# A change to a kernel

A Trainium2 kernel in Tile. Each change is traced through the code before it is run; then its result is given, and at the end why.

## The inputs

From the reference program:

~~~python
D_MODEL = 1024
BATCH = 1
SEQ = 1024
DEPTH = 1
CTX_LEN = 256
GRID_W = 64
MLA_HEADS = 8
NOPE_DIM = 64
ROPE_DIM = 32
V_DIM = 64
QK_DIM = NOPE_DIM + ROPE_DIM
Q_LORA = 256
KV_LORA = 128
MLA_WIDTH = MLA_HEADS * V_DIM
F_GROUPS = 4
F_GROUP_DIM = 128
F_WIDTH = F_GROUPS * F_GROUP_DIM
D_MIX = MLA_WIDTH + F_WIDTH
IN_SPLITS = (Q_LORA, KV_LORA, ROPE_DIM, MLA_WIDTH, F_WIDTH, F_WIDTH)
D_IN = sum(IN_SPLITS)
ROPE_BASE = 10000.0
Q_BLOCK = 128
LN_EPS = 1e-6
DEEPNORM_ALPHA = (2.0 * DEPTH) ** 0.25
DEEPNORM_BETA = (8.0 * DEPTH) ** -0.25
kernel_name = "hybrid_mla_fnet_prefix_block"
_drawn_inputs = setup_inputs
def setup_inputs(seed: int = 0) -> dict:
    key = jax.random.key(seed)
    ks = jax.random.split(key, 20)
    f32 = jnp.float32
    nrm = lambda k, shape, s: jax.random.normal(k, shape, f32) * s
    return {
        "x": nrm(ks[0], (BATCH, SEQ, D_MODEL), 1.0),
        "c": nrm(ks[1], (BATCH, D_MODEL), 1.0),
        "ctx": nrm(ks[2], (BATCH, CTX_LEN, D_MODEL), 1.0),
        "c_ctx": nrm(ks[3], (D_MODEL,), 1.0),
        "w_ada": nrm(ks[4], (DEPTH, D_MODEL, 3 * D_MODEL), 0.5 * D_MODEL ** -0.5),
        "b_ada": nrm(ks[5], (DEPTH, 3 * D_MODEL), 0.02),
        "w_in": nrm(ks[6], (DEPTH, D_MODEL, D_IN), D_MODEL ** -0.5),
        "b_in": nrm(ks[7], (DEPTH, D_IN), 0.02),
        "q_norm_g": 1.0 + nrm(ks[8], (DEPTH, Q_LORA), 0.02),
        "w_q_up": nrm(ks[9], (DEPTH, Q_LORA, MLA_HEADS * QK_DIM), Q_LORA ** -0.5),
        "kv_norm_g": 1.0 + nrm(ks[10], (DEPTH, KV_LORA), 0.02),
        "w_kv_up": nrm(ks[11], (DEPTH, KV_LORA, MLA_HEADS * (NOPE_DIM + V_DIM)), KV_LORA ** -0.5),
        "w_fourier": nrm(ks[12], (DEPTH, F_WIDTH, F_WIDTH), F_WIDTH ** -0.5),
        "b_fourier": nrm(ks[13], (DEPTH, F_WIDTH), 0.02),
        "w_out": nrm(ks[14], (DEPTH, D_MIX, D_MODEL), DEEPNORM_BETA * D_MIX ** -0.5),
        "b_out": nrm(ks[15], (DEPTH, D_MODEL), 0.02),
        "post_ln_g": 1.0 + nrm(ks[16], (DEPTH, D_MODEL), 0.02),
        "post_ln_b": nrm(ks[17], (DEPTH, D_MODEL), 0.02),
    }
def setup_inputs(seed=0):
    import zlib
    import numpy as np
    out = dict(_drawn_inputs(seed))
    spreads = {}
    factors = {'ctx': 8.0,
     'c_ctx': 8.0,
     'b_ada': 8.0,
     'b_in': 8.0,
     'q_norm_g': 8.0,
     'w_q_up': 8.0,
     'kv_norm_g': 8.0,
     'w_kv_up': 3.114,
     'b_fourier': 64.0,
     'b_out': 22.193,
     'post_ln_g': 7.963,
     'post_ln_b': 8.226}
    for name, (base, spread) in spreads.items():
        noise = np.random.default_rng([zlib.crc32(name.encode()), seed]).standard_normal(out[name].shape)
        drawn = base * np.exp(spread * noise) if base else spread * noise
        out[name] = __import__('jax').numpy.asarray(drawn.astype(out[name].dtype))
    for name, factor in factors.items():
        out[name] = (out[name] * factor).astype(out[name].dtype)
    return out
~~~

## The kernel

This version passes the check below. Parts that the changes do not touch are left out, as marked.

~~~python
import math
from contextlib import ExitStack
import numpy as np
import concourse.bass as bass
import concourse.tile as tile
from concourse import mybir
from concourse.masks import make_identity
from concourse._compat import with_exitstack
F32 = mybir.dt.float32
F32R = mybir.dt.float32r
F16 = mybir.dt.float16
I32 = mybir.dt.int32
AF = mybir.ActivationFunctionType
ALU = mybir.AluOpType
AX = mybir.AxisListType
ET = mybir.EngineType
PSUM = bass.MemoryType.PSUM
P = 128
D = 1024
T = 1024
TC = 256
HEADS = 8
QK = 96
EPS = 1e-6
ALPHA = 2.0 ** 0.25
SCALE = 1.0 / math.sqrt(QK)
NU4 = int('30')
PVT = '1' == '1'
RP = '0' == '1'
MAN = 'PVAGS'
ON_PE = set()
KCUT = ((0, 1, 2, 3), (4, 5, 6, 7), (8, 9))
SEQ = "h0' s S0b f ga S0a P0 S1a P1 S1c S0c m0 l0' gv S1b c0 x1' h1' t0 Ra m1 Rv x0 c1 t1 l1' f ga gv".split()
PVL = eval('[[0,1,2,3,4],[5,6,7,8,9]]')
TABP = eval('(("to", 0),)')
HI_CUTS = (((0, 1280, 'a'),), ((0, 1280, 'a'),))
LO_CUTS = (((0, 1280, 'p'),), ((0, 1280, 'p'),))
RBE = 'p'
GME = 'p'
SEQ2 = "h0' S0b f ga S0a E P0 S1a P1 S1c S0c m0 l0' gv S1b c0 x1' h1' t0 Ra m1 Rv x0 c1 t1 l1' f ga gv s s E s s E s s E".split()
NSEQ2 = int('30')
NLAST = int('28')
HI_LAST = HI_CUTS
LO_LAST = LO_CUTS
INSIDE = ((4, 18, 20, True), (5, 28, 31, False), (6, 29, 31, False), (7, 30, 31, False), (0, 31, 32, False), (1, 32, 32, False))
NHI = int('8')
EB = int('3')
FT = eval("{'k': [0, 0, 1], 'q': [1, 2], 'r': 4, 'p': [5, 5], 'v': [11, 14, 15, 16, 17], 'g': 29}")
ETB = int('3')
LAG = int('2')
EHB = int('3')
BP = False
BQ = {"0": False, "1": True, "v": "v"}['0']
BV = False
BACC = {'dynamic_dma_scratch_size': int('1024')}
LIFT = 15.0 * math.log(2.0)
@with_exitstack
def tile_hybrid_block(ctx: ExitStack, tc: tile.TileContext, a, out, dbg=None):
    nc = tc.nc
    const = ctx.enter_context(tc.tile_pool(name="const", bufs=1))
    big = ctx.enter_context(tc.tile_pool(name="big", bufs=NU4))
    small = ctx.enter_context(tc.tile_pool(name="small", bufs=2))
    def u4(shape, dt, name):
        return big.tile(shape, dt, tag="u4", name=name)
    def u5(shape, dt, name):
        return pools["e"].tile(shape, dt, tag="E", name=name, bufs=EB)
    pools = {}
    def tr(name):
        return pools["tr"].tile([P, 512], F32, tag="tr", name=name)
    def split(hi, lo, src, eng=None):
        nc.gpsimd.tensor_scalar(out=hi, in0=src, scalar1=1.0, scalar2=0.0, op0=ALU.mult, op1=ALU.add)
        (eng or nc.vector).tensor_tensor(out=lo, in0=src, in1=hi.bitcast(F32), op=ALU.subtract)
    rest = []
    def hi_v(hi, lo, src):
        nc.vector.tensor_scalar(out=hi, in0=src, scalar1=1.0, scalar2=0.0, op0=ALU.mult, op1=ALU.add)
        rest.append((hi, lo, src))
    def lo_v():
        hi, lo, src = rest.pop()
        nc.vector.tensor_tensor(out=lo, in0=src, in1=hi.bitcast(F32), op=ALU.subtract)
    def value(hi):
        return hi.bitcast(F32) if hi.dtype == F32R else hi
    def split_ps(hi, lo, ps, scale=None):
        if scale is None:
            nc.scalar.activation(out=hi, in_=ps, func=AF.Copy)
            nc.vector.tensor_tensor(out=lo, in0=ps, in1=value(hi), op=ALU.subtract)
        else:
            nc.scalar.activation(out=hi, in_=ps, func=AF.Copy, scale=scale)
            nc.vector.scalar_tensor_tensor(out=lo, in0=ps, scalar=scale, in1=value(hi),
                                           op0=ALU.mult, op1=ALU.subtract)
    def rsqrt(y, v, n):
        hv = small.tile([P, n], F32, tag="rs_v", name="rs_v")
        t = small.tile([P, n], F32, tag="rs_t", name="rs_t")
        nc.scalar.activation(out=t, in_=v, func=AF.Sqrt, bias=eps)
        nc.vector.tensor_scalar(out=hv, in0=v, scalar1=EPS, scalar2=-0.5, op0=ALU.add, op1=ALU.mult)
        nc.vector.reciprocal(out=y, in_=t)
        if n == 1:
            nc.vector.scalar_tensor_tensor(out=t, in0=y, scalar=hv, in1=y, op0=ALU.mult, op1=ALU.mult)
        else:
            nc.vector.tensor_tensor(out=t, in0=y, in1=y, op=ALU.mult)
            nc.vector.tensor_tensor(out=t, in0=t, in1=hv, op=ALU.mult)
        nc.vector.scalar_tensor_tensor(out=y, in0=t, scalar=1.5, in1=y, op0=ALU.add, op1=ALU.mult)
    def ln_stats(mv, xt):
        st = small.tile([P, 2, 6], F32, tag="bn", name="bn")
        for i in range(2):
            nc.vector.bn_stats(out=st[:, i, :], in_=xt[:, i * 512:(i + 1) * 512])
        nc.vector.bn_aggr(out=mv, in_=st)
    def dump(name, ap):
        if dbg is not None and name in dbg:
            nc.sync.dma_start(out=dbg[name], in_=ap)
    def mm3(ps, pairs, start=True):
        n = len(pairs)
        for i, (sh, sl, mh, ml) in enumerate(pairs):
            nc.tensor.matmul(ps, lhsT=sh, rhs=mh, start=(start and i == 0), stop=False)
            nc.tensor.matmul(ps, lhsT=sh, rhs=ml, start=False, stop=False)
            nc.tensor.matmul(ps, lhsT=sl, rhs=mh, start=False, stop=(i == n - 1))
    cols = const.tile([P, 51], F32, name="cols")
    nc.sync.dma_start(out=cols, in_=a["cols"])
    cc, bada, bfm, qg, kg, bfo = (cols[:, c0:c1] for c0, c1 in ((0, 16), (16, 32), (32, 44), (44, 46), (46, 47), (47, 51)))
    lift = const.tile([P, 1], F32, name="lift")
    nc.vector.memset(lift, LIFT)
    eps = const.tile([P, 1], F32, name="eps")
    nc.vector.memset(eps, EPS)
    ident = const.tile([P, P], F32, name="ident")
    make_identity(nc, ident)
    sel4 = const.tile([P, 4], F32, name="sel4")
    nc.vector.tensor_tensor(out=sel4[:, 0:2], in0=ident[:, 0:2], in1=ident[:, 32:34], op=ALU.add)
    nc.vector.tensor_tensor(out=sel4[:, 2:4], in0=ident[:, 64:66], in1=ident[:, 96:98], op=ALU.add)
    tr_ctx, ps_ctx, start_ctx = ExitStack(), ExitStack(), ExitStack()
    pools["tr"] = tr_ctx.enter_context(tc.tile_pool(name="ps_tr", bufs=3, space=PSUM, reuse_waits="tile"))
    pools["mm"] = ps_ctx.enter_context(tc.tile_pool(name="ps_mm", bufs=5, space=PSUM, reuse_waits="tile"))
    init = start_ctx.enter_context(tc.tile_pool(name="init", bufs=int("18"), reuse_waits="tile"))
    sc32 = init.tile([P, 8, 32], F32, tag="sc32", name="sc32", bufs=1)
    nc.vector.memset(sc32, 0.0)
    nc.scalar.activation(out=sc32[:, :, 0:2], in_=cc.rearrange("p (k t) -> p k t", t=2), func=AF.Silu)
    def i4(shape, name):
        return init.tile(shape, F32, tag="i4", name=name)
    def mm(name):
        return pools["mm"].tile([P, 512], F32, tag="mm", name=name)
    x_t = [None] * 8
    def load_x(t):
        x_t[t] = i4([P, D], f"x{t}")
        nc.sync.dma_start(out=x_t[t], in_=a["x"][t * P:(t + 1) * P, :])
    w_in = a["w_in"].rearrange("(k p) c -> p k c", p=P)
    class WBlock:
        def __init__(self, col, late=False):
            self.late, self.col, self.hi, self.lo, self.raw = late, col, [None] * 8, [None] * 8, [None] * 2
        def load(self):
            for kh in range(2):
                self.load_half(kh)
        def load_half(self, kh):
            raw = i4([P, 4, 256], f"wr{self.col}_{kh}") if self.late else u4([P, 4, 256], F32, f"wr{self.col}_{kh}")
            nc.sync.dma_start(out=raw, in_=w_in[:, 4 * kh:4 * kh + 4, self.col:self.col + 256])
            self.raw[kh] = raw
        def split(self, kh, act=False, k0=0, k1=4):
            if k0 == 0:
                self.parts = (u4([P, 4, 256], F32R, f"wh{self.col}_{kh}"),
                              u4([P, 4, 256], F32R, f"wl{self.col}_{kh}"))
            hi, lo = self.parts
            (split_ps if act else split)(hi[:, k0:k1], lo[:, k0:k1], self.raw[kh][:, k0:k1])
            for k in range(k0, k1):
                self.hi[4 * kh + k] = hi[:, k, :]
                self.lo[4 * kh + k] = lo[:, k, :]
    class WPack:
        def __init__(self, col):
            self.col, self.raw = col, {}
            self.blocks = [WBlock(col + 256 * b) for b in range(3)]
        def load(self, kh, i):
            raw = self.raw[kh, i] = u4([P, 4, 256], F32, f"wr{kh}{i}")
            for k in range(4):
                b0, b1 = max(0, 4 * i - 3 * k), min(3, 4 * i + 4 - 3 * k)
                if b0 < b1:
                    p0 = 3 * k + b0 - 4 * i
                    nc.sync.dma_start(out=raw[:, p0:p0 + b1 - b0, :].rearrange("p b c -> p (b c)"),
                                      in_=w_in[:, 4 * kh + k, self.col + 256 * b0:self.col + 256 * b1])
        def split(self, kh, i, how=None, p0=0, p1=4):
            if p0 == 0:
                self.parts = (u4([P, 4, 256], F32R, f"wh{kh}{i}"), u4([P, 4, 256], F32R, f"wl{kh}{i}"))
            hi, lo = self.parts
            (how or split)(hi[:, p0:p1], lo[:, p0:p1], self.raw[kh, i][:, p0:p1])
            for p in range(p0, p1):
                k, b = divmod(4 * i + p, 3)
                self.blocks[b].hi[4 * kh + k] = hi[:, p, :]
                self.blocks[b].lo[4 * kh + k] = lo[:, p, :]
    mod = const.tile([P, 8, 4], F32, name="mod")
    w_mod = a["w_ada"].rearrange("(k p) (s c) -> p k s c", p=P, s=3)
    GROUPS = [(i,) for i in range(8)]
    ada, ada_ps, ada_rows = {}, {}, {}
    def load_group(g):
        n = P * len(GROUPS[g])
        kk = 512 // n
        c0 = P * GROUPS[g][0]
        for k0 in range(0, 8, kk):
            w = i4([P, kk, 2, n], f"wada{g}_{k0}")
            for j in range(2):
                nc.sync.dma_start(out=w[:, :, j], in_=w_mod[:, k0:k0 + kk, j, c0:c0 + n])
            for i in range(kk):
                ada[g, k0 + i] = w[:, i]
    def ada_mms(g):
        n = P * len(GROUPS[g])
        ps = ada_ps[g] = tr(f"ada{g}")
        for c in range(4):
            for j in range(4):
                k = 2 * c + j % 2
                nc.tensor.matmul(ps[32 * j:32 * j + 32, 0:n], lhsT=sc32[:, k, :], rhs=ada[g, k][:, j // 2],
                                 start=(c == 0), stop=(c == 3), tile_position=(0, 32 * j))
        row = small.tile([P, 256], F32, tag="h", name="row", bufs=4)
        nc.scalar.activation(out=row[:, 0:n], in_=ps[:, 0:n], func=AF.Copy)
        ada_rows[g] = row
    def ada_out(g):
        row, pt, m = ada_rows[g], ada_ps[g][:, 256:264], len(GROUPS[g])
        for i in range(m):
            nc.tensor.matmul(pt[:, 4 * i:4 * i + 4], lhsT=row[:, i * P:(i + 1) * P], rhs=sel4, start=True, stop=True)
        pv = pt[:, 0:4 * m].rearrange("p (i j) -> p i j", j=4)
        d0 = GROUPS[g][0]
        dts = slice(d0, d0 + m)
        nc.vector.tensor_tensor(out=mod[:, dts, 0:2], in0=pv[:, :, 0:2],
                                in1=bada[:, d0:d0 + m].unsqueeze(2).to_broadcast([P, m, 2]), op=ALU.add)
        nc.vector.scalar_tensor_tensor(out=mod[:, dts, 2:4], in0=pv[:, :, 2:4], scalar=1.0,
                                       in1=bada[:, 8 + d0:8 + d0 + m].unsqueeze(2).to_broadcast([P, m, 2]),
                                       op0=ALU.add, op1=ALU.add)
    def norm_factors(tiles, which, mv=None):
        n = len(tiles)
        if mv is None:
            mv = small.tile([P, n, 2], F32, tag="mv", name=f"mv_{which}")
            for i, t in enumerate(tiles):
                ln_stats(mv[:, i, :], t)
        nm = small.tile([P, n], F32, tag="nm", name=f"nm_{which}")
        nc.vector.tensor_scalar_mul(nm, mv[:, :, 0], -1.0)
        rs = small.tile([P, n], F32, tag="rs", name=f"rs_{which}")
        rsqrt(rs, mv[:, :, 1], n)
        return nm, rs
    def layer_norm(tiles, which, engines=("v",)):
        layer_norm_apply(tiles, norm_factors(tiles, which), engines)
    def layer_norm_apply(tiles, factors, engines=("v",), cs=slice(0, D)):
        nm, rs = factors
        for i, t in enumerate(tiles):
            eng = {"v": nc.vector, "g": nc.gpsimd}[engines[i % len(engines)]]
            eng.tensor_scalar(out=t[:, cs], in0=t[:, cs], scalar1=nm[:, i:i + 1], scalar2=rs[:, i:i + 1],
                              op0=ALU.add, op1=ALU.mult)
    def modulate(tiles, dt, which, hi, lo):
        n = len(tiles) * P
        pt = tr(f"h{which}_{dt}")
        for i, t in enumerate(tiles):
            nc.tensor.transpose(pt[:, i * P:(i + 1) * P], t[:, dt * P:(dt + 1) * P], ident)
        h = small.tile([P, 512], F32, tag="h", name="h", bufs=4)
        nc.scalar.activation(out=h[:, :n], in_=pt[:, :n], func=AF.Identity,
                             scale=mod[:, dt, 2 + which:3 + which], bias=mod[:, dt, which:which + 1])
        split(hi, lo, h[:, :n])
    hT = {}
    GATES = [(8, 1440, 0), (8, 1440 + 256, 1), (0, 416, 0), (0, 416 + 256, 1)]
# ... lines 251 to 253 left out
    def fm_mms(ps, w, m, half, ks, parts=range(3)):
        cs = slice(m * P, (m + 1) * P)
        for k in ks:
            h = hT[k, half]
            for p in parts:
                nc.tensor.matmul(ps, lhsT=(w.hi, w.lo, w.hi)[p][k][:, cs], rhs=h[:, p // 2],
                                 start=(k == 0 and p == 0), stop=(k == 7 and p == 2))
    fps, xps, xnT = {}, {}, {}
    def x_tr(half, dt, ts=range(4)):
        if ts[0] == 0:
            xps[half, dt] = tr(f"x{half}_{dt}")
        pt = xps[half, dt]
        for t in ts:
            nc.tensor.transpose(pt[:, t * P:(t + 1) * P], x_t[4 * half + t][:, dt * P:(dt + 1) * P], ident)
    def x_out(half, dt):
        if (half, dt // 2) not in xnT:
            shape, name = [P, 2, 512], f"xnT{half}{dt // 2}"
            xnT[half, dt // 2] = i4(shape, name) if half else u4(shape, F32, name)
        nc.scalar.activation(out=xnT[half, dt // 2][:, dt % 2], in_=xps[half, dt], func=AF.Copy)
    def xT(half, dt):
        x_tr(half, dt)
        x_out(half, dt)
    def h_tile(half, dt):
        if half == 1 and dt < NHI:
            hh = hT[dt, half] = init.tile([P, 2, 512], F32R, tag="i4", name=f"h{half}{dt}")
        else:
            hh = hT[dt, half] = u4([P, 2, 512], F32R, f"h{half}{dt}")
        xt, sc, sh = xnT[half, dt // 2][:, dt % 2], mod[:, dt, 2:3], mod[:, dt, 0:1]
        h = small.tile([P, 512], F32, tag="h", name="h", bufs=4)
        nc.scalar.activation(out=hh[:, 0], in_=xt, func=AF.Identity, scale=sc, bias=sh)
        nc.gpsimd.tensor_scalar(out=h, in0=xt, scalar1=sc, scalar2=sh, op0=ALU.mult, op1=ALU.add)
        nc.vector.tensor_tensor(out=hh[:, 1], in0=h, in1=hh[:, 0].bitcast(F32), op=ALU.subtract)
    def h_first(half, dt):
        hh = hT[dt, half] = u4([P, 2, 512], F32R, f"h{half}{dt}")
        xt, sc, sh = xps[half, dt], mod[:, dt, 2:3], mod[:, dt, 0:1]
        h = small.tile([P, 512], F32, tag="h", name="h", bufs=4)
        nc.scalar.activation(out=hh[:, 0], in_=xt, func=AF.Identity, scale=sc, bias=sh)
        nc.vector.tensor_scalar(out=h, in0=xt, scalar1=sc, scalar2=sh, op0=ALU.mult, op1=ALU.add)
        nc.vector.tensor_tensor(out=hh[:, 1], in0=h, in1=hh[:, 0].bitcast(F32), op=ALU.subtract)
    def fin(half, dt, gs, parts=range(3)):
        for g in gs:
            if dt == 0 and 0 in parts:
                name = f"fin{g}_{half}"
                fps[g, half] = mm(name) if g < 5 else tr(name)
            fm_mms(fps[g, half], wf[g // 2], g % 2, half, (dt,), parts)
# ... lines 299 to 314 left out
    gpart = const.tile([P, 512], F32, name="gpart")
    w_gate = {}
    dram = ctx.enter_context(tc.tile_pool(name="dram", bufs=1, space=bass.MemoryType.DRAM))
    gsum = dram.tile([2, 512], F32, name="gsum")
    def load_gate(ks):
        for k in ks:
            w_gate[k] = i4([P, 1024], f"wgate{k}")
            nc.sync.dma_start(out=w_gate[k], in_=a["w_ada"][k * P:(k + 1) * P, 2048:3072])
    def gate_mms(cs):
        ps = tr(f"gate{cs[0]}")
        for c in cs:
            for j in range(4):
                k = 2 * c + j % 2
                nc.tensor.matmul(ps[32 * j:32 * j + 32, :], lhsT=sc32[:, k, :],
                                 rhs=w_gate[k][:, 512 * (j // 2):512 * (j // 2) + 512], start=(c == cs[0]),
                                 stop=(c == cs[-1]), tile_position=(0, 32 * j))
        nc.vector.tensor_tensor(out=gpart, in0=ps, in1=gpart, op=ALU.add)
    def gate_sums():
        t = small.tile([P, 512], F32, tag="h", name="gsum", bufs=4)
        for r in (0, 64):
            nc.sync.dma_start(out=t[r:r + 1, :], in_=gpart[r + 32:r + 33, :])
        for r in (0, 64):
            nc.vector.tensor_tensor(out=gpart[r:r + 1, :], in0=gpart[r:r + 1, :], in1=t[r:r + 1, :], op=ALU.add)
            nc.sync.dma_start(out=gsum[r // 64:r // 64 + 1, :], in_=gpart[r:r + 1, :])
    def gate_part(b, half):
        base, col, j = GATES[b]
        hs = slice(512 * half, 512 * half + 512)
        for m in range(2):
            i = 2 * j + m
            ps = mm(f"g{base}{j}{half}{m}")
            fm_mms(ps, gw[b], m, half, range(8))
            if half == 0:
                (gm if base == 0 else gf).append(u4([P, T], F32, f"gt{base}{i}"))
            dst = gm[i] if base == 0 else gf[i]
            nc.scalar.activation(out=dst[:, hs], in_=ps, func=AF.Silu, bias=bfm[:, base + i:base + i + 1])
    def warm_up(n):
        for i in range(n):
            nc.tensor.matmul(warm_ps[:, 0:P], lhsT=ident, rhs=ident, start=True, stop=True)
    warm_ps = mm("warm_up")
    with tc.manual_schedule(engines={ET.PE, ET.SP, ET.DVE, ET.Pool}):
# ... lines 355 to 365 left out
        load_gate(range(4))
        factors = norm_factors(x_t[0:4], "x0")
        layer_norm_apply(x_t[0:4], factors, ("v", "v", "g", "g"), slice(0, 512))
        warm_up(24)
# ... lines 370 to 373 left out
        x_tr(0, 0, (2, 3))
        wpack.split(0, 0, hi_v, 0, 3)
        h_first(0, 0)
        xT(0, 1)
# ... lines 378 to 380 left out
        for p in range(3):
# ... lines 382 to 384 left out
            if p == 1:
                ada_out(1)
                h_tile(0, 1)
                wpack.split(0, 0, split_ps, 3, 4)
                wpack.split(0, 1, split_ps)
        xT(0, 2)
        mv1 = small.tile([P, 4, 2], F32, tag="mv", name="mv_x1")
        for dt in range(1, 8):
            if dt < 7:
                ada_mms(dt + 1)
                fin(0, dt, (0, 1, 2))
                if dt == 6:
                    factors = norm_factors(x_t[4:8], "x1", mv1)
                ada_out(dt + 1)
                if dt == 6:
                    layer_norm_apply(x_t[4:8], factors, ("v",), slice(0, 256))
                h_tile(0, dt + 1)
                if dt + 1 < 6:
                    wpack.split((dt + 1) // 3, (dt + 1) % 3, split_ps if dt < 2 else split)
                for t in {4: (4, 5), 5: (6, 7)}.get(dt, ()):
                    ln_stats(mv1[:, t - 4, :], x_t[t])
# ... lines 406 to 417 left out
        for dt in range(7):
# ... lines 419 to 430 left out
            if dt == 5:
                gw[1].split(0)
                gw[1].split(1)
        for g in range(6):
            fin(1, 7, (g,))
            fin_out(1, g)
    wt_hi, wt_lo, wtr = [], [], []
    def load_wt():
        for k2 in range(4):
            raw = i4([P, 2, 416], f"wtr{k2}")
            nc.sync.dma_start(out=raw, in_=w_in[:, 2 * k2:2 * k2 + 2, 0:416])
            wtr.append(raw)
    for b in range(1, 4):
# ... lines 444 to 448 left out
        if b < 3:
            gw[b + 1].split(0)
            gw[b + 1].split(1)
        else:
            for k2 in range(4):
                hi = u4([P, 2, 416], F32R, f"wth{k2}")
                lo = u4([P, 2, 416], F32R, f"wtl{k2}")
                split(hi, lo, wtr[k2])
                for k in range(2):
                    wt_hi.append(hi[:, k, :])
# ... lines 459 to 471 left out
    ssq = const.tile([P, 8], F32, name="ssq")
    ssk = const.tile([P, 10], F32, name="ssk")
    rq = const.tile([P, 8], F32, name="rq")
    rk = const.tile([P, 10], F32, name="rk")
    rcos = const.tile([P, 8, 32], F32, name="rcos")
    rsin = const.tile([P, 8, 32], F32, name="rsin")
    nc.sync.dma_start(out=rcos, in_=a["rcos"])
    nc.sync.dma_start(out=rsin, in_=a["rsin"])
    def rope(dst, src, cos, sin, n, eng):
        t2 = small.tile([P, n, 32], F32, tag=f"rope{n}", name="rope", bufs=2 if n == 2 else 3)
        eng.tensor_tensor(out=dst, in0=src, in1=cos, op=ALU.mult)
        for hf in range(2):
            o, s = slice(16 * hf, 16 * hf + 16), slice(16 - 16 * hf, 32 - 16 * hf)
            eng.tensor_tensor(out=t2[:, :, o], in0=src[:, :, s], in1=sin[:, :, o], op=ALU.mult)
        nc.gpsimd.tensor_tensor(out=dst, in0=dst, in1=t2, op=ALU.add)
# ... lines 487 to 490 left out
    def token_tile(t):
# ... lines 492 to 501 left out
        sq = small.tile([P, 512], F32, tag="h", name="sq", bufs=4)
        if t < 8:
            nc.scalar.activation(out=sq[:, 0:256], in_=pt_(t)[:, 0:256], func=AF.Square, accum_out=ssq[:, t:t + 1])
        nc.scalar.activation(out=sq[:, 0:128], in_=pt_(t)[:, 256:384], func=AF.Square, accum_out=ssk[:, t:t + 1])
    def normalise(t0, t1):
        ts = slice(t0, t1)
        if t0 < 8:
            nc.vector.tensor_scalar_mul(ssq[:, ts], ssq[:, ts], 1.0 / 256)
            rsqrt(rq[:, ts], ssq[:, ts], t1 - t0)
        nc.vector.tensor_scalar_mul(ssk[:, ts], ssk[:, ts], 1.0 / 128)
        rsqrt(rk[:, ts], ssk[:, ts], t1 - t0)
        for t in range(t0, t1):
            if t < 8:
                nc.vector.tensor_scalar_mul(pt_(t)[:, 0:256], pt_(t)[:, 0:256], rq[:, t:t + 1])
            nc.vector.tensor_scalar_mul(pt_(t)[:, 256:384], pt_(t)[:, 256:384], rk[:, t:t + 1])
        for t in range(t0, t1, 2):
            src, dst = psb[t // 2][:, :, 384:416], kr[:, t:t + 2, 64:96]
            if t < 8:
# ... lines 520 to 522 left out
    def latents_t(hf):
        cs = slice(512 * hf, 512 * hf + 512)
        for kt in range(2):
            pt = tr(f"qt{kt}{hf}")
            for i in range(4):
                nc.tensor.transpose(pt[:, i * P:(i + 1) * P], pt_(4 * hf + i)[:, kt * P:(kt + 1) * P], ident)
            split_ps(qT_hi[kt][:, cs], qT_lo[kt][:, cs], pt, scale=qg[:, kt:kt + 1])
        pt = tr(f"ckt{hf}")
        for i in range(4):
            nc.tensor.transpose(pt[:, i * P:(i + 1) * P], pt_(4 * hf + i)[:, 256:384], ident)
        split_ps(ck_hi[:, cs], ck_lo[:, cs], pt, scale=kg)
# ... lines 534 to 541 left out
    for kt in range(2):
# ... lines 543 to 545 left out
        lo = u4([P, 768], F32R, f"wql{kt}")
        split(hi, lo, raw)
        wq.append((hi, lo))
    for t in range(4, 8):
# ... lines 550 to 561 left out
    dft = const.tile([P, P], F32, name="dft")
# ... lines 563 to 572 left out
    def map_weights():
        wp = u4([P, 2, 512], F32, "wp")
        wm = u4([P, 2, 512], F32, "wm")
        nc.gpsimd.tensor_tensor(out=wp, in0=wfa, in1=wfr, op=ALU.add)
        nc.gpsimd.tensor_tensor(out=wm, in0=wfa, in1=wfr, op=ALU.subtract)
        wp_hi, wp_lo = u4([P, 2, 512], F32R, "wph"), u4([P, 2, 512], F32R, "wpl")
        wm_hi, wm_lo = u4([P, 2, 512], F32R, "wmh"), u4([P, 2, 512], F32R, "wml")
        split(wp_hi, wp_lo, wp)
        split(wm_hi, wm_lo, wm)
        return wp_hi, wp_lo, wm_hi, wm_lo
    WP = int('1')
# ... lines 584 to 586 left out
    def q_mms(t, hg):
        sl = slice(t * P, (t + 1) * P)
        ps = mm(f"qup{t}{hg}")
        cs = slice(384 * hg, 384 * hg + 384)
        mm3(ps[:, 0:384], [(qT_hi[k][:, sl], qT_lo[k][:, sl], wq[k][0][:, cs], wq[k][1][:, cs])
                           for k in range(2)])
        qps[t, hg] = ps
    def q_out(t, hg):
        ps = qps[t, hg]
        pv = ps[:, 0:384].rearrange("p (h d) -> p h d", d=QK)
        nc.scalar.activation(out=q_sb[hg][:, :, t, 0:64], in_=pv[:, :, 0:64], func=AF.Copy)
        rope(q_sb[hg][:, :, t, 64:96], pv[:, :, 64:96], rcos[:, t, :].unsqueeze(1).to_broadcast([P, 4, 32]),
             rsin[:, t, :].unsqueeze(1).to_broadcast([P, 4, 32]), 4, nc.vector)
    with tc.manual_schedule(engines={ET.PE}):
# ... lines 601 to 611 left out
        pools["e"] = mid_ctx.enter_context(tc.tile_pool(name="epool", bufs=2, reuse_waits="tile"))
        qpool = mid_ctx.enter_context(tc.tile_pool(name="qpool", bufs=2, reuse_waits="tile"))
        q_sb = [qpool.tile([P, 4, 8, QK], F32, tag="q", name=f"q_sb{i}") for i in range(2)]
        def tables(nm, NK):
            tabs = []
            for ty in range(2):
                raw = u4([P, 4, NK], F32, f"{nm}r{ty}")
                nc.sync.dma_start(out=raw, in_=a[nm][ty])
                hi, lo = u4([P, 4, NK], F32R, f"{nm}h{ty}"), u4([P, 4, NK], F32R, f"{nm}l{ty}")
                for hf in range(2):
                    split(hi[:, 2 * hf:2 * hf + 2], lo[:, 2 * hf:2 * hf + 2], raw[:, 2 * hf:2 * hf + 2], nc.gpsimd if (nm, ty) in TABP else None)
                tabs.append([(hi[:, nt], lo[:, nt]) for nt in range(4)])
            return tabs
# ... lines 625 to 640 left out
    wv = u4([P, 2, 512], F32R, "wv")
    split(wk[:, 0, :], wk[:, 1, :], wkr[:, 0, :])
    def ck(i, hl):
        if i < 8:
            return (ck_hi, ck_lo)[hl][:, i * P:(i + 1) * P]
        return ckc[:, hl, (i - 8) * P:(i - 7) * P]
    late = {"on": False, "a": [], "v": []}
    def on_act(f):
        late["a"].append(f) if late["on"] else f()
    def on_dve(f):
        late["v"].append(f) if late["on"] else f()
    def evac(hi, lo, ps, pool, scale=None):
# ... lines 653 to 664 left out
        t = small.tile([P, 512], F32, tag="h", name="sp", bufs=4)
# ... lines 666 to 685 left out
    V = {}
    def build_v(grp, i2, pool):
        if grp == 0 and i2 % 2 == 0:
            V[grp, i2 // 2] = u4([P, 2, 2, 4, 2, 64], F16, f"V{grp}{i2}")
        elif i2 == 0:
            v = qpool.tile([P, 5, 2, 4, 2, 64], F16, tag="q", name="V1")
# ... lines 692 to 701 left out
    def build_qt(h, half, pool):
        pt = tr(f"qh{h}{half}")
        for i in range(4):
            nc.tensor.transpose(pt[0:QK, i * P:(i + 1) * P], q_sb[h // 4][:, h % 4, 4 * half + i, :], ident)
        QT = u4([P, 2, 512], F32R, f"QT{h}{half}")
        evac(QT[0:QK, 0, :], QT[0:QK, 1, :], pt[0:QK, :], pool, -SCALE)
        QTs[h, half] = QT
    NSET = 3
    KTh, KTl, KTc = [], [], []
    def key_rope():
        for s in range(NSET):
            KTh.append(u4([P, T], F32R, f"KTh{s}"))
            KTl.append(u4([P, T], F32R, f"KTl{s}"))
            if s == 0:
                c0 = u4([P, 2, 2, TC], F32R, "KTc0")
        KTc.extend([c0[:, 0], c0[:, 1], ckc_k1[:, 1]])
        for hf in range(3):
            n = 4 if hf < 2 else 2
# ... lines 720 to 727 left out
    def key_rope_copy(s):
        for dst, src in ((KTh[s], KTh[0]), (KTl[s], KTl[0]), (KTc[s], KTc[0])):
            nc.sync.dma_start(out=dst[64:96].bitcast(F32), in_=src[64:96].bitcast(F32))
    mixf = gf
    pqs = []
    for par in range(2):
        pq = []
        for nt in range(4):
# ... lines 736 to 741 left out
            else:
                if nt % 2 == 0:
                    t2 = pools["e"].tile([P, 2, 2, 2, 4, 64], F32R, tag="ET", name=f"pqs{par}{nt}", bufs=ETB)
# ... lines 745 to 750 left out
    nyq = pools["e"].tile([72, 2, 258], F32R, tag="EH", name="nyq", bufs=EHB)
    nc.gpsimd.memset(nyq.bitcast(F32), 0.0)
    wn = pools["e"].tile([72, 2, 512], F32R, tag="EH", name="wn", bufs=EHB)
# ... lines 754 to 756 left out
    def first_keys():
        key_rope()
        for c in range(3):
            build_kt(0, c, False)
        build_qt(0, 0, False)
    KR = int("0")
    for par, NK in enumerate((258, 256)):
# ... lines 764 to 770 left out
        if par == 0:
            AT, BT = (u5([P, 2, 2, NK], F32R, f"{ab}T0") for ab in "AB")
        else:
            both = pools["e"].tile([P, 2, 2, 2, NK], F32R, tag="ET", name="ABT1", bufs=ETB)
            AT, BT = both[:, 0], both[:, 1]
        NT_ = nyq[:, par]
# ... lines 777 to 794 left out
        if par == 0:
            wsq = small.tile([P, 512], F32R, tag="h", name="wsq", bufs=4)
            nc.scalar.activation(out=wsq, in_=wkr[:, 1, :], func=AF.Square, scale=kg)
            ones = small.tile([P, P], F32R, tag="h", name="ones", bufs=4)
# ... lines 799 to 802 left out
            vscale = const.tile([P, 2, 4], F32, name="vscale")
# ... lines 804 to 808 left out
        if par == 1:
            vrow = mm("vrow")
            dg = small.tile([P, 512], F32R, tag="h", name="dg", bufs=4)
# ... lines 812 to 814 left out
            nc.vector.tensor_tensor(out=wkr[:, 1, :], in0=wkr[:, 1, :], in1=vrow, op=ALU.mult)
            split(wv[:, 0, :], wv[:, 1, :], wkr[:, 1, :])
    def fourier_out(par, m, alloc):
        AT, BT, NT_ = four[par]
        NK = (258, 256)[par]
# ... lines 820 to 826 left out
        ta = small.tile([P, 512], F32, tag="h", name="ta", bufs=4)
# ... lines 828 to 833 left out
        for ks, r0, r1, op in outs:
            tf = small.tile([P, 512], F32, tag="h", name="tf", bufs=4)
# ... lines 836 to 846 left out
    pools["tr"] = at_ctx.enter_context(tc.tile_pool(name="ps_tr2", bufs=3, space=PSUM, reuse_waits="tile"))
    ps_s = at_ctx.enter_context(tc.tile_pool(name="ps_s", bufs=1, space=PSUM, reuse_waits="tile"))
    SL = [ps_s.tile([P, 1024], F32, tag=f"SL{j}", name=f"SL{j}") for j in range(2)]
    SC = ps_s.tile([P, 512], F32, tag="SC", name="SC")
    class Pair:
        def __init__(self, n):
            self.n, self.h, self.pr = n, n // 4, n % 4
            self.grp, self.e = self.h // 4, self.h % 2
            self.E, self.EH, self.ET = [None, None], [None, None], None
            self.mx = None
            self.po = None
            self.pt = {}
        def q(self, j):
            QT = QTs[self.h, self.pr // 2]
            qs = slice(((2 * self.pr + j) % 4) * P, ((2 * self.pr + j) % 4) * P + P)
            return QT[0:QK, 0, qs], QT[0:QK, 1, qs]
        def s_lat(self, j, c):
            s = self.h % NSET
            if c < 2:
                cs = slice(512 * c, 512 * c + 512)
                k, to = (KTh[s][0:QK, cs], KTl[s][0:QK, cs]), SL[j][:, cs]
            else:
                k, to = (KTc[s][0:QK, 0, :], KTc[s][0:QK, 1, :]), SC[:, 256 * j:256 * j + 256]
            mm3(to, [(*self.q(j), *k)])
        def minimum(self, j, src, dst, c):
            nc.vector.tensor_scalar(out=dst, in0=src, scalar1=0.0, scalar2=3e38, op0=ALU.add, op1=ALU.min,
                                    accum_out=self.mx[:, c:c + 1])
        def max_lat(self, j):
            if j == 0:
                self.mx = small.tile([P, 6], F32, tag="mx", name="mx")
            self.E[j] = u5([P, 1280], F32, "E")
            self.minimum(j, SL[j], self.E[j][:, 0:1024], 2 + j)
        def max_ctx(self, j):
            self.minimum(j, SC[:, 256 * j:256 * j + 256], self.E[j][:, 1024:1280], 4 + j)
        def bias(self, j):
            nc.vector.tensor_scalar(out=self.mx[:, j:j + 1], in0=self.mx[:, 2 + j:3 + j], scalar1=self.mx[:, 4 + j:5 + j],
                                    scalar2=LIFT, op0=ALU.min, op1=ALU.add)
        def exp(self, j):
            qt = 2 * self.pr + j
            nc.scalar.activation(out=self.E[j], in_=self.E[j], func=AF.Exp, scale=-1.0, bias=self.mx[:, j:j + 1],
                                 accum_out=sums[self.h][:, qt:qt + 1])
        def hi(self, j):
            self.EH[j] = pools["e"].tile([P, 2, 1280], F16, tag="EH", name="EH", bufs=EHB)
            for c0, c1, eng in (HI_LAST if self.n >= NLAST else HI_CUTS)[j]:
                o, i = self.EH[j][:, 0, c0:c1], self.E[j][:, c0:c1]
                if eng == "a":
                    nc.scalar.activation(out=o, in_=i, func=AF.Copy)
                else:
                    {"v": nc.vector, "p": nc.gpsimd}[eng].tensor_scalar(out=o, in0=i, scalar1=1.0, scalar2=0.0,
                                                                        op0=ALU.mult, op1=ALU.add)
        def lo(self, j):
            for c0, c1, eng in (LO_LAST if self.n >= NLAST else LO_CUTS)[j]:
                cs = slice(c0, c1)
                {"v": nc.vector, "p": nc.gpsimd}[eng].tensor_tensor(
                    out=self.EH[j][:, 1, cs], in0=self.E[j][:, cs], in1=self.EH[j][:, 0, cs], op=ALU.subtract)
            self.weights_t()
            nc.sync.dma_start(out=self.ET[:, j], in_=self.EH[j].rearrange("p l k -> p (l k)"), transpose=True)
        def weights_t(self):
            if self.ET is None:
                self.ET = pools["e"].tile([P, 2, 20, P], F16, tag="ET", name="ET", bufs=ETB)
        def on_pe(self, j):
            return (self.n, j) in ON_PE
        def e_tr(self, j, c):
            self.weights_t()
            kts = KCUT[c]
            pt = self.pt[j, c] = tr("et")
            for i, kt in enumerate(kts):
                nc.tensor.transpose(pt[:, i * P:(i + 1) * P], self.E[j][:, kt * P:(kt + 1) * P], ident)
        def e_out(self, j, c, what="av"):
            k0, n = KCUT[c][0], len(KCUT[c])
            pt = self.pt[j, c][:, 0:n * P].rearrange("p (k q) -> p k q", q=P)
            hi, lo = self.ET[:, j, k0:k0 + n], self.ET[:, j, 10 + k0:10 + k0 + n]
            if "a" in what:
                nc.scalar.activation(out=hi, in_=pt, func=AF.Copy)
            if "v" in what:
                nc.vector.tensor_tensor(out=lo, in0=pt, in1=hi, op=ALU.subtract)
# ... lines 923 to 938 left out
        def pv_top(self):
            mine, other = self.rows()
            self.pvt = small.tile([P, 512], F32, tag="h", name="pvt", bufs=4)
            nc.scalar.activation(out=self.pvt[mine, 0:256], in_=self.po[other, 0:256], func=AF.Copy)
            if RP:
                nc.scalar.activation(out=self.pvt[mine, 256:512], in_=self.po[mine, 0:256], func=AF.Copy)
        def rows(self):
            e = self.e
            return slice(64 * e, 64 * e + 64), slice(64 - 64 * e, 128 - 64 * e)
        def pv_out(self):
            mine, other = self.rows()
            (nc.gpsimd if RP else nc.vector).tensor_tensor(
                out=ats[self.h // 2][mine, 256 * self.pr:256 * self.pr + 256],
                in0=self.pvt[mine, 256:512] if RP else self.po[mine, 0:256], in1=self.pvt[mine, 0:256], op=ALU.add)
    ats, sums, rinv, rbs = {}, {}, {}, {}
    def sum_rows(h):
        rinv[h] = small.tile([P, 8], F32, tag="ri", name="ri", bufs=3)
        nc.vector.reciprocal(out=rinv[h], in_=sums[h])
    def finish_rows(pair, half):
        rb = small.tile([P, 4, 2, 64], F32, tag="h", name="rb", bufs=4)
        for e in range(2):
            o, i = rb[:, :, e, :], rinv[2 * pair + e][:, 4 * half:4 * half + 4].unsqueeze(2).to_broadcast([P, 4, 64])
            if RBE == "a":
                nc.scalar.activation(out=o, in_=i, func=AF.Copy)
            else:
                nc.gpsimd.tensor_scalar(out=o, in0=i, scalar1=1.0, scalar2=0.0, op0=ALU.mult, op1=ALU.add)
        rbs[pair, half] = rb
    def finish_pair(pair, half):
        hs = slice(512 * half, 512 * half + 512)
        rb = rbs[pair, half]
        pt = tr(f"r{pair}{half}")
        for i in range(4):
            nc.tensor.transpose(pt[:, i * P:(i + 1) * P], rb[:, i].rearrange("p a b -> p (a b)"), ident)
        def out():
            nc.vector.scalar_tensor_tensor(out=gm[pair][:, hs], in0=pt, scalar=vscale[:, 0, pair:pair + 1],
                                           in1=gm[pair][:, hs], op0=ALU.mult, op1=ALU.mult)
            {'v': nc.vector, 'p': nc.gpsimd}[GME].tensor_tensor(out=gm[pair][:, hs], in0=ats[pair][:, hs], in1=gm[pair][:, hs], op=ALU.mult)
        on_dve(out)
    ORDER = [4, 5, 6, 7, 0, 1, 2, 3]
    wo, mix, gate = {}, {}, []
    def gate_rows():
        g = u4([P, D], F32, "gate")
        for j in range(2):
            nc.sync.dma_start(out=g[:, 512 * j:512 * j + 512], in_=gsum[j:j + 1, :].to_broadcast([P, 512]))
        gate.append(g)
    raws = {}
    def load_wo(kt, alloc=None):
        raws[kt] = alloc(f"wor{kt}") if alloc else u4([P, D], F32, f"wor{kt}")
        nc.sync.dma_start(out=raws[kt], in_=a["w_out"][kt * P:(kt + 1) * P, :])
    def prep(kt, n=1, part=None, how=None):
        part = part or (lambda name: u4([P, D], F32R, name))
        src = mixf[kt - 4] if kt >= 4 else gm[kt]
        cs = [slice(D // n * i, D // n * (i + 1)) for i in range(n)]
        def parts(to, name, c, x):
            if kt not in to:
                to[kt] = (part(f"{name}h{kt}"), part(f"{name}l{kt}"))
            (how or split_ps)(to[kt][0][:, c], to[kt][1][:, c], x[:, c])
        return ([lambda c=c: parts(wo, "wo", c, raws[kt]) for c in cs]
                + [lambda c=c: parts(mix, "m", c, src) for c in cs])
    def split_p(hi, lo, src):
        split(hi, lo, src, nc.gpsimd)
    HALVES = ((0, 512), (512, 1024))
    def out_mms(ps, t, i, cuts=HALVES):
        sl = slice(t * P, (t + 1) * P)
        kt = ORDER[i]
        mh, ml = mix[kt][0][:, sl], mix[kt][1][:, sl]
        wh, wl = wo[kt]
        for st, w in ((mh, wh), (mh, wl), (ml, wh)):
            for c in cuts:
                nc.tensor.matmul(ps[c], lhsT=st, rhs=w[:, c[0]:c[1]], start=(i == 0 and st is mh and w is wh),
                                 stop=(i == 7 and st is ml))
    def po_t(t):
        if t % 4 < 2:
            return {c: SL[t % 4][:, c[0]:c[1]] for c in HALVES}
        if t % 4 == 2:
            return {c: tr(f"o{t}{c[0]}") for c in HALVES}
        return {HALVES[0]: SC, HALVES[1]: tr(f"o{t}")}
    NP = 4 * HEADS
    fills = {n: [] for n in range(NP + LAG)}
    fills[0] = [lambda: build_qt(0, 1, False)] + [lambda i2=i2: build_v(0, i2, False) for i2 in range(3, 5)]
    for h in range(HEADS - 1):
# ... lines 1020 to 1022 left out
        for hf in range(2):
            fills[4 * h + FT['q'][hf]].append(lambda hf=hf, h1=h + 1: build_qt(h1, hf, BQ))
        if h % 2:
            p = h // 2
# ... lines 1027 to 1033 left out
    def start_head(h):
        if h % 2 == 0:
            ats[h // 2] = u4([P, T], F32, f"at{h}")
        sums[h] = small.tile([P, 8], F32, tag="sums", name="sums")
    steps, pss = [], {}
    early = [(t, i) for i in range(4) for t in range(2)]
    done = set()
    start_head(0)
    key_rope_copy(1)
    key_rope_copy(2)
    warm = small.tile([P, 1], F32, tag="warm", name="warm")
    nc.scalar.activation(out=warm, in_=ta[:, 0:1], func=AF.Exp, scale=0.0)
    p0 = pairs[0]
    with tc.manual_schedule(engines={ET.PE}):
        VA, VB = eval('(1,3)')
# ... lines 1049 to 1053 left out
        for i2 in range(VA, VB):
            build_v(0, i2, False)
        if "m0'" not in SEQ:
            p0.max_lat(0)
        if "c0'" not in SEQ:
            p0.max_ctx(0)
        if "t0'" not in SEQ:
            p0.bias(0)
        if "x0'" not in SEQ:
            p0.exp(0)
        if "h0'" not in SEQ and not p0.on_pe(0):
            p0.hi(0)
        if "l0'" not in SEQ and not p0.on_pe(0):
            p0.lo(0)
        p0.s_lat(1, 0)
        p0.s_lat(1, 1)
        p0.s_lat(1, 2)
        for i2 in range(VB, 3):
            build_v(0, i2, False)
        if "m1'" not in SEQ:
            p0.max_lat(1)
        if "c1'" not in SEQ:
            p0.max_ctx(1)
        if "t1'" not in SEQ:
            p0.bias(1)
        if "x1'" not in SEQ:
            p0.exp(1)
        if "h1'" not in SEQ:
            p0.hi(1)
        if "l1'" not in SEQ:
            p0.lo(1)
        for m in range(2, 4):
# ... lines 1086 to 1088 left out
    with tc.manual_schedule(engines={{'P': ET.PE, 'V': ET.DVE, 'A': ET.Activation, 'G': ET.Pool, 'S': ET.SP}[c] for c in MAN}):
        for n in range(NP + LAG):
# ... lines 1091 to 1098 left out
            for kt, _, r, beside in INSIDE:
                if n == r:
                    steps += prep(kt, 2, how=split_p) if beside else prep(kt)
            for op in (SEQ2 if n >= NSEQ2 else SEQ):
                k = int(op[1]) if len(op) > 1 and op[1].isdigit() else 0
                who, c = nxt, op[0]
# ... lines 1105 to 1122 left out
                elif c == "x":
                    who.exp(k)
                elif op == "ga" or op == "gv":
                    for ab in ("a" if op == "ga" else "av"):
                        for f in late[ab]:
                            f()
# ... lines 1129 to 1140 left out
                elif c == "R":
                    who.pv_out() if op == "Rv" else who.pv_top()
                elif c == "f":
                    if fill:
# ... lines 1145 to 1176 left out
    tail = ctx.enter_context(tc.tile_pool(name="tail", bufs=8, reuse_waits="tile"))
    def tl(name):
        return tail.tile([P, D], F32, tag="tl", name=name)
    def tw(name):
        return tail.tile([P, D], F32R, tag="tw", name=name)
# ... lines 1182 to 1192 left out
    def finish(t, ps):
# ... lines 1194 to 1197 left out
        st = small.tile([P, 3, 6], F32, tag="bnf", name="bnf")
        for j, c in enumerate(ps):
            cs = slice(*c)
            y = small.tile([P, 512], F32, tag="h", name="y", bufs=4)[:, 0:c[1] - c[0]]
# ... lines 1202 to 1204 left out
        mv = small.tile([P, 2], F32, tag="mvf", name="mvf")
        nc.vector.bn_aggr(out=mv, in_=st[:, 0:len(ps), :])
        rs = small.tile([P, 1], F32, tag="rsf", name="rsf")
        if t == 7:
            nm = small.tile([P, 1], F32, tag="nmf", name="nmf")
# ... lines 1210 to 1255 left out
    def tab(k):
        ang = 2 * np.pi * ((n[:, None] * k[None, :]) % 1024) / 1024
        t = np.stack([np.cos(ang), np.sin(ang)])
        return np.ascontiguousarray(t.reshape(2, 4, 128, -1).transpose(0, 2, 1, 3)).astype(np.float32)
# ... lines 1260 to 1292 left out
def kernel(**inputs):
# ... lines 1294 to 1298 left out
    for name, v in arrays.items():
        feed[f"in_{name}_dram"] = v
        aps[name] = nc.dram_tensor(f"in_{name}_dram", v.shape, mybir.dt.from_np(v.dtype), kind="ExternalInput").ap()
    out = nc.dram_tensor("out_0_dram", (1024, 1024), F32, kind="ExternalOutput").ap()
# ... lines 1303 to 1307 left out
~~~

## The check

Each version is built for the chip and then run in the instruction-level simulator with its race detector on. The run must end, and the outputs must be finite and agree with the reference within bounds. A version can fail by a data race, a semaphore race, a deadlock, NaN or inf, wrong values, a read of memory that it has not written, or a refusal by the build. The simulator fills memory that was never written with NaN and refuses most reads of bytes that still belong to an earlier tile. Tile gives a tile its slot at its first write; tiles of one tag take their slots in the order in which the code first writes them, while other ready work may be reordered; a deadlock over slots is found when the kernel is built.

## Change 1, to the kernel above

~~~diff
--- before.py
+++ after.py
@@ -28,16 +28,16 @@
 PVT = '1' == '1'
 RP = '0' == '1'
 MAN = 'PVAGS'
-ON_PE = set()
+ON_PE = {(n, 1) for n in range(19, 30, 2)}
 KCUT = ((0, 1, 2, 3), (4, 5, 6, 7), (8, 9))
-SEQ = "h0' s S0b f ga S0a P0 S1a P1 S1c S0c m0 l0' gv S1b c0 x1' h1' t0 Ra m1 Rv x0 c1 t1 l1' f ga gv".split()
+SEQ = "h0' s S0b f ga S0a P0 S1a P1 S1c S0c m0 l0' gv S1b c0 x1' T1a' T1b' h1' t0 U1a' T1c' Ra m1 Rv U1b' U1c' x0 c1 t1 l1' f ga gv".split()
 PVL = eval('[[0,1,2,3,4],[5,6,7,8,9]]')
 TABP = eval('(("to", 0),)')
 HI_CUTS = (((0, 1280, 'a'),), ((0, 1280, 'a'),))
 LO_CUTS = (((0, 1280, 'p'),), ((0, 1280, 'p'),))
 RBE = 'p'
 GME = 'p'
-SEQ2 = "h0' S0b f ga S0a E P0 S1a P1 S1c S0c m0 l0' gv S1b c0 x1' h1' t0 Ra m1 Rv x0 c1 t1 l1' f ga gv s s E s s E s s E".split()
+SEQ2 = "h0' S0b f ga S0a E P0 S1a P1 S1c S0c m0 l0' gv S1b c0 x1' T1a' T1b' h1' t0 U1a' T1c' Ra m1 Rv U1b' U1c' x0 c1 t1 l1' f ga gv s s E s s E s s E".split()
 NSEQ2 = int('30')
 NLAST = int('28')
 HI_LAST = HI_CUTS
~~~

### Trace

1. Hunks.
 - `ON_PE` goes from empty to {(19,1),(21,1),(23,1),(25,1),(27,1),(29,1)}. It is read by `on_pe`.
 - `SEQ` gains T1a', T1b', U1a', T1c', U1b', U1c'. By name these reach `e_tr` and `e_out`: tag "tr" (PSUM), tag "ET", reads of "E", and fewer "EH" tiles.
 - `SEQ2` gains the same tokens and is used from n = 30.

2. Is the dispatch right? `k = int(op[1])` gives 1 for "T1a'", and `c = op[0]` gives T or U. The branches for T, U, h and l lie in left-out lines, so the `on_pe` guards there are unseen. Their design shows in `e_tr`, `e_out` and `on_pe`, which are already complete, and in the printed prologue guard `not p0.on_pe(0)`. The prologue's h1/l1 lines carry no guard, but "h1'" and "l1'" are in SEQ, and pair 0 is not in the set. The hidden branches are not guessed at.

3. Which pair does the prime name? The prologue scores pair 0 and leaves x1', h1' and l1' to the loop, so a primed token at n works on pair n, and an unprimed one such as m0 or m1 on `nxt`. At n = 0 and n = 18 the set holds no member, so nothing should be transposed on the PE. At n = 19 pair 19, j = 1, is a member. The last is n = 29, still under SEQ. From n = 30 no pair is a member, so SEQ2's new tokens have no work under such a guard.

4. Operands of `e_tr`. `self.E[j][:, kt*P:...]` is F32 [128,128] in SBUF, `ident` is F32, and the output is F32 in one 2 KiB bank. KCUT gives 4, 4 and 2 blocks, so at most 512 columns. E[1] is written by `max_lat(1)` and `max_ctx(1)` over columns 0:1280 and then exponentiated by x1', which stands directly before T1a'. Block 9 ends at 1280. Legal and written.

5. Operands of `e_out`. The ACT copy reads `pt` and writes F16 SBUF; the DVE subtract takes `pt` from PSUM and `hi` from SBUF, so only one PSUM input, which is what the Trainium skill's PSUM page allows for VectorE. For c = 2 the view is `[:, 0:256]`, k0 = 8, n = 2: exactly what was transposed. DVE reads `hi` after ACT wrote it, so the two reads of that bank are ordered by the data dependence.

6. Does the layout match the DMA path? The transposing DMA turns EH's "(l k)", 2560 columns, into 20 blocks: 0–9 hi and 10–19 lo. `e_out` writes `k0:k0+n` and `10+k0:10+k0+n`; over the three cuts that fills 0–9 and 10–19. Each block has key rows and query columns in both paths. No block is missed, so PV meets the same arrangement.

7. Values: hi is F16 of E and lo is E − hi, the same split as `hi`/`lo`. LIFT bounds E near 2^15, inside F16.

8. Could tag "tr", 3 slots, lock up? PSUM holds SL 4 banks, SC 1, tr 3: eight, unchanged. Suppose po takes one from P0 to Rv (its allocation is unseen). The early fill's evacuations are drained by ga and the first gv, both before T1a'. T1a' and T1b' then take the other two. T1c' needs T1a's slot, released by U1a', which precedes it. Of the three transposes, U1a' needs only T1a', on ACT and on DVE. DVE order is t0, U1a', m1, Rv, U1b', U1c'; ACT is x1', U1a', Ra, U1b', U1c', x0. None of these waits on T1c' except U1c', and T1c' waits only on U1a'. The closing f comes after U1c', when all three are free. No cycle.

9. Tag "E", 3 slots: E0(n), E1(n), E0(n+1). At m1, E1(n+1) needs E0(n), freed by l0' on Pool, issued earlier. At iteration n+1, m0 needs E1(n), freed by T1c' in iteration n. Earlier release than before; closed.

10. Tag "ET", 3 slots: pair n's tile is first written by l0', before U1a', and `weights_t` returns the existing one. It reuses pair n−3's slot, whose PV at lag 2 was at n−1. ET[:,0] by DMA and ET[:,1] by engines are disjoint, and PV waits on both through the tile's dependencies. EH merely has fewer tiles.

11. Weighing. The riskiest new access is T1c's write into a reused tr bank; U1a', which releases that slot and does not wait on T1c', closes it. Operands, layout and slot order hold in the printed lines. What remains is the unseen T/U/h/l dispatch and the number of tr tiles live there. The forecast is a pass.

Verdict before the run: it passes the check (chance of passing: 83 in 100).

### Result

The version passed the check. It also gave the right result on a Trainium2 chip.

## Why change 1 passed

A near version deadlocked:

~~~text
DeadlockException: Deadlock detected!
Tile et_4250 (needed by I-4251, InstMatmult from kernel.py::914) is waiting for a slot of tag 'tr' of pool 'ps_tr2' (bufs=3); all of that tag's slots are held by et_4240, et_4245, pv_4201.
If the tiles on a line above must be live at the same time, raise bufs= for their tag or give some of them another tag.
  line 1303, in kernel: with tile.TileContext(nc, schedule_with_timeline_sim=True) as tc:
~~~

From that version to this one:

~~~diff
--- before.py
+++ after.py
@@ -31,5 +31,5 @@
 ON_PE = {(n, 1) for n in range(19, 30, 2)}
 KCUT = ((0, 1, 2, 3), (4, 5, 6, 7), (8, 9))
-SEQ = "h0' s S0b f ga S0a P0 S1a P1 S1c S0c m0 l0' gv S1b T1a' T1b' T1c' c0 x1' h1' t0 U1a' Ra m1 Rv U1b' U1c' x0 c1 t1 l1' f ga gv".split()
+SEQ = "h0' s S0b f ga S0a P0 S1a P1 S1c S0c m0 l0' gv S1b c0 x1' T1a' T1b' h1' t0 U1a' T1c' Ra m1 Rv U1b' U1c' x0 c1 t1 l1' f ga gv".split()
 PVL = eval('[[0,1,2,3,4],[5,6,7,8,9]]')
 TABP = eval('(("to", 0),)')
@@ -38,5 +38,5 @@
 RBE = 'p'
 GME = 'p'
-SEQ2 = "h0' S0b f ga S0a E P0 S1a P1 S1c S0c m0 l0' gv S1b T1a' T1b' T1c' c0 x1' h1' t0 U1a' Ra m1 Rv U1b' U1c' x0 c1 t1 l1' f ga gv s s E s s E s s E".split()
+SEQ2 = "h0' S0b f ga S0a E P0 S1a P1 S1c S0c m0 l0' gv S1b c0 x1' T1a' T1b' h1' t0 U1a' T1c' Ra m1 Rv U1b' U1c' x0 c1 t1 l1' f ga gv s s E s s E s s E".split()
 NSEQ2 = int('30')
 NLAST = int('28')
~~~

The riskiest place is tag "tr" with `bufs=3` in `ps_tr2`. `MAN = 'PVAGS'` keeps PE, DVE, ACT, Pool and SP in code order, and `e_tr` takes a fresh "tr" tile per cut in `KCUT`, three for each pair in `ON_PE`.

The message of the near version shows the slots full: `et_4240`, `et_4245` and `pv_4201` held all three when `et_4250` needed one. There `T1a' T1b' T1c'` stood together, before `x1'` and before any U token. The pv tile is likely kept until `Rv`.

Neither release could come. `U1a'` follows `x1'` on ACT; `exp` writes `self.E[j]` in place, so it must wait for the third transpose, which reads that tile and waits for the slot. `Rv` follows `U1a'` on DVE. That is a cycle.

In the passing version `U1a'` stands before `T1c'` and after `x1'`, so the first et tile is read by ACT and DVE with no need of the third. `x1'` before `T1a'` also means that the transposes read exponentiated weights; the near order would have transposed them before `exp` (not run). The rule that a tile gets its slot at its first write comes from the stated check; that all three slots were held comes from the message.

The trace in hindsight. Step 8 decided it: "T1c' needs T1a's slot, released by U1a', which precedes it", with one slot supposed held by po. The message confirms that holder, `pv_4201`. Step 4 saw `x1'` before T1a' as a matter of values; it did not say that the in-place `exp` would close a cycle if all three transposes, T1c' included, stood before `x1'`.

Steps 2 and 3 rested on the unseen dispatch, step 8 on unseen pv allocation and evacuations of the fills, and step 10 on where the loop runs PV, which is not printed (`LAG = int('2')` is). The pass settles that these hold together for this version in the simulator, and the chip run gave the right result.

To carry over. When transposes through a small PSUM tag are added to a manually ordered loop, count the tiles of that tag already live, and check that the copy-out freeing a slot stands behind nothing that waits on the write that needs it.
